# A change to a kernel

A Trainium2 kernel in raw Bass. Each change is traced through the code before it is run; then its result is given, and at the end why.

## The inputs

From the reference program:

~~~python
D_MODEL = 2048
BATCH = 1
SEQ = 256
DEPTH = 1
LRU_WIDTH = D_MODEL
LRU_HEADS = 16
LRU_HEAD_DIM = LRU_WIDTH // LRU_HEADS
CONV_W = 4
LRU_C = 8.0
HEAD_DIM = 128
N_Q_HEADS = 16
N_KV_HEADS = 4
GQA_GROUP = N_Q_HEADS // N_KV_HEADS
WINDOW = 128
ATTN_WIDTH = N_Q_HEADS * HEAD_DIM
KV_WIDTH = N_KV_HEADS * HEAD_DIM
N_BRANCHES = 2
C_IN = 2 * LRU_WIDTH + ATTN_WIDTH + 2 * KV_WIDTH + N_BRANCHES * D_MODEL
SPLITS = tuple(np.cumsum([LRU_WIDTH, LRU_WIDTH, ATTN_WIDTH, KV_WIDTH, KV_WIDTH]).tolist())
FFN_HIDDEN = int(math.ceil(8 * D_MODEL / 3 / 256) * 256)
N_MOD = 6
EPS = 1e-6
HYENA_WIDTH = 1024
CONV_WIDTH = 3
FILTER_EMB_DIM = 33
FILTER_HIDDEN = 64
DECAY_TARGET = 1e-2
FAST_DECAY_PCT = 0.3
SLOW_DECAY_PCT = 1.5
DECAY_SHIFT = 0.05
N_HEADS = 8
QK_NOPE_DIM = 128
QK_ROPE_DIM = 64
V_HEAD_DIM = 128
Q_LORA_RANK = 512
KV_LORA_RANK = 256
ROPE_THETA = 10000.0
Q_BLOCK = 128
ATTN_WIDTH_2 = N_HEADS * V_HEAD_DIM
MIX_WIDTH = HYENA_WIDTH + ATTN_WIDTH_2
D_FF = 5632
def setup_inputs(seed=0):
    out = dict(first_inputs(seed))
    for name, value in second_inputs(seed + 1).items():
        if name != "x":
            out[name + "_2"] = value
    return out
def setup_inputs(seed=0):
    import zlib
    import numpy as np
    out = dict(_drawn_inputs(seed))
    spreads = {}
    factors = {'norm1_g': 3.307,
     'b_in': 3.093,
     'conv_b': 3.752,
     'lru_ba': 8.0,
     'lru_bx': 8.0,
     'sinks': 6.008,
     'norm2_g': 3.456,
     'q_norm_gain_2': 7.015,
     'ffn_conv_b_2': 5.156,
     'filt_b1_2': 2.819}
    for name, (base, spread) in spreads.items():
        noise = np.random.default_rng([zlib.crc32(name.encode()), seed]).standard_normal(out[name].shape)
        drawn = base * np.exp(spread * noise) if base else spread * noise
        out[name] = __import__('jax').numpy.asarray(drawn.astype(out[name].dtype))
    for name, factor in factors.items():
        out[name] = (out[name] * factor).astype(out[name].dtype)
    return out
~~~

## The kernel

This version passes the check below. Parts that the changes do not touch are left out, as marked.

~~~python
from collections import defaultdict
from contextlib import ExitStack
import numpy as np
import concourse.bass as bass
import concourse.mybir as mybir
F32 = mybir.dt.float32
F32R = mybir.dt.float32r
ALU = mybir.AluOpType
ACT = mybir.ActivationFunctionType
AX = mybir.AxisListType
P = 128
S = 256
DM = 2048
KT = 16
# ... lines 15 to 18 left out
RING = 6
USLOTS = 5
UNIT = 1024
LOWS = 640
NU = 14
FOUR = NU // 2
WHOLE = 4 * FOUR
# ... lines 26 to 37 left out
        self.sem, self.by, self.n, self.after = sem, by, 0, {}
# ... lines 39 to 45 left out
    def last(self):
        return self.sem, self.n
# ... lines 48 to 56 left out
    def wait_ge(self, sem, v):
        if v > self.seen.get(id(sem), 0):
            self.e.wait_ge(sem, v)
            self.seen[id(sem)] = v
# ... lines 61 to 109 left out
def ring_plan():
# ... lines 111 to 131 left out
    for n, item in enumerate(halves(w), 2 * NU):
        plan.append(item)
        while ada and np.interp(n, *ADA_PACE) > 128 - len(ada):
# ... lines 135 to 150 left out
def gemm_order():
    g = [(("u", o), 16) for o in range(16)] + [(("kv", o), 16) for o in range(8)]
    g += [(("q", o), 16) for o in range(16)] + [(("gt", o), 16) for o in range(16)]
    for n in range(4):
        g += [(("ml", n), 16), (("lo", n), 16)]
    g += [((s, n), 16) for s in ("ma", "ao", "wo") for n in range(4)]
# ... lines 157 to 161 left out
    for j in range(2):
        g += [(("h1", j), 16), (("h2", j), 16)]
    g += [(("vn", n), 2) for n in range(2)] + [(("kn", h), 2) for h in range(8)] + [(("qn", h), 4) for h in range(8)]
    g += [(("qp", 0), 4)]
    for j in range(2, 8):
        g += [(("h1", j), 16), (("h2", j), 16)]
# ... lines 168 to 173 left out
MOVING = {"ml": 512, "lo": 512, "ma": 512, "ao": 512, "wo": 512, "fg": 512, "fu": 512, "fd": 512, "cq": 512, "ck": 320, "vn": 512, "qp": 512, "mx": 512, "gd": 512}
# ... lines 175 to 179 left out
BY_HALF = {("wo", 3), ("mx", 3), ("gd", 2, 3)}
# ... lines 181 to 187 left out
def banks_in_turn():
    banks, before, half, half_before, holder, n, m, halves_of = {}, {}, {}, {}, [None] * 4, 0, 0, [None] * 2
    for k, _ in ORDER:
        if k in GROUPS[0]:
# ... lines 192 to 194 left out
            continue
# ... lines 196 to 198 left out
        for tb, i in enumerate(own):
# ... lines 200 to 216 left out
BEGIN, NUNITS = units_of_gemms()
PLAN = ring_plan()
UNIT_OF = {}
for _i, _k in enumerate(PLAN):
    if _k[0] not in ("ada", "first"):
        UNIT_OF[_i] = WHOLE + len(UNIT_OF)
assert len(UNIT_OF) == NUNITS - WHOLE
ADA_END = {k[1]: i for i, k in enumerate(PLAN) if k[0] == "ada"}
# ... lines 225 to 230 stand in the diff
START = 4 * KT
HEADS_OF = [(2 * n, 2 * n + 1, 8 + 2 * n, 9 + 2 * n) for n in range(4)]
CONV = [1 + 9 * h // 4 for h in range(16)]
GATED = [c + 4 for c in CONV]
LAST = [GATED[4 * q + 3] for q in range(4)]
STEPS = LAST[3] + 8
def ramp_steps():
    out, begun, ready = [], 0, 0
    for j in range(KT):
        row = []
        while ready < min(j + 4, KT):
# ... lines 242 to 253 left out
def _program(nc, d, out, ctx):
# ... lines 255 to 261 left out
        return made + [sb(*views[-1])]
    def signal(name, by=1):
        s = Signal(ctx.enter_context(nc.semaphore("s_" + name)), by)
        signals.append(s)
        return s
    signals = []
    W = sb("W", [P, RING, 1024])
# ... lines 269 to 274 stand in the diff
    XB = [XB_[:, k, :] for k in range(KT)]
    RES = sb("RES", [P, 2, DM])
    G1 = sb("G1", [P, KT, S])
    G2 = sb("G2", [P, 4096])
    G3 = sb("G3", [P, 4160])
    ACC = sb("ACC", [P, 2, 1024])
    AP_ = sb("AP", [P, 2 * ADA_PARTS])
# ... lines 282 to 284 left out
    MOD = sb("MOD", [P, 96])
    SM = sb("SM", [P, 128])
    NS = sb("NS", [P, 120])
    AUX = sb("AUX", [P, 4 * S])
    SQ = [AUX[:, S * i:S * (i + 1)] for i in range(2)]
# ... lines 290 to 293 left out
    TT = [TTS[:, S * i:S * (i + 1)] for i in range(4)]
# ... lines 295 to 297 left out
    MB = [PS[i][:, :] for i in range(4, 8)]
# ... lines 299 to 304 left out
    def part(name, tb, n=0):
        c = 2 * sum(PARTS[k] for k in list(PARTS)[:list(PARTS).index(name)]) + tb * PARTS[name] + n
        return NS[:, c:c + 1]
    def parts(name):
        c = 2 * sum(PARTS[k] for k in list(PARTS)[:list(PARTS).index(name)])
        return NS[:, c:c + 2 * PARTS[name]].rearrange("p (b n) -> p b n", b=2)
    def scalars(name, kind):
        if kind == 0 and PARTS[name] == 1:
            c = 2 * sum(PARTS[k] for k in list(PARTS)[:list(PARTS).index(name)])
        else:
            c = 58 + 20 * kind + 2 * list(PARTS).index(name)
        return NS[:, c:c + 2]
    def by_half(x, tb):
        return x if tb is None else x[:, tb:tb + 1]
    def total(name, tb=None):
        return by_half(scalars(name, 0), tb)
    def rooted(name, tb=None):
        return by_half(scalars(name, 1), tb)
    def inverse_of(name, tb=None):
        return by_half(scalars(name, 2), tb)
    def event_of(name, tb=None):
        return name if tb is None else (name, tb)
# ... lines 327 to 333 left out
    SC = SM[:, 96:112]
# ... lines 335 to 358 left out
    XS = G2[:, :].rearrange("p (b n) -> p b n", b=2)
# ... lines 360 to 402 left out
    mm = signal("pe_gemm")
    crp = signal("pe_c_row")
    flp = signal("pe_filter")
    turned = signal("pe_turn")
# ... lines 407 to 413 left out
    hi = signal("act_hi")
# ... lines 415 to 423 left out
    xh = signal("act_x_hi")
    lra = signal("act_lru")
    ta = signal("act_temp")
# ... lines 427 to 431 left out
    lo = signal("dve_lo")
# ... lines 433 to 438 left out
    tv = signal("dve_temp")
    xl = signal("dve_x_lo")
# ... lines 441 to 448 left out
    BANK, TEMP, SQUARE = defaultdict(lambda: MB[0]), defaultdict(lambda: TT[0]), defaultdict(lambda: SQ[0])
# ... lines 450 to 467 left out
    def sync(e):
# ... lines 469 to 475 left out
        for n, kind in enumerate(PLAN):
# ... lines 477 to 480 left out
            if n >= RING:
                m = n - RING
                w.wait_ge(*(lo[UNIT_OF[m]] if m in UNIT_OF else adv[m]))
# ... lines 484 to 488 left out
            e.dma_start(W[:, n % RING, :], src).then_inc(*landed[n % RING](n))
    def pool(e):
        w = Waits(e)
        w.wait_ge(*loaded["cs"]["cs"])
        for u in range(WHOLE):
            n = KT * u // FOUR
            w.wait_ge(*landed[n % RING][n])
            if u >= len(WU):
                w.wait_ge(*mm["unit", u - len(WU)])
# ... lines 498 to 500 left out
        w.wait_ge(*landed[(START - 1) % RING][START - 1])
        w.wait_ge(*sl["kf", 7])
        e.dma_start(kf_dram, G1[:, :, :].rearrange("p a n -> p (a n)")).then_inc(*stored("kf"))
        w.wait_ge(*turned["x", 7])
# ... lines 505 to 511 left out
        def gate_row(g, s, row, name):
# ... lines 513 to 515 left out
            e.dma_start(gate_dram[g].rearrange("a (c p) -> p (a c)", p=P), MOD[:, c:c + 16],
# ... lines 517 to 524 left out
        w.wait_ge(*rs[("wo", 3)])
# ... lines 526 to 541 left out
        for tb in range(2):
# ... lines 543 to 546 left out
    def tensor(e):
        w = Waits(e)
        bg = Background()
        misc, spare = Ring([x[:, :] for x in PS[3:7]], BANK), Ring([x[:, :] for x in PS[0:3]], BANK)
# ... lines 551 to 561 left out
        def columns(n, last=False):
            u, c = divmod(done["column"], UNIT)
            done["column"] += n
            if c == 0:
                bg.step()
                if u < WHOLE:
                    w.wait_ge(*first[u % len(WU)][u])
                else:
                    w.wait_ge(*lo[u])
            elif c == LOWS and bg.width > 2:
                bg.step()
            if n == MOVING["ck"] and (last or c + 2 * n > UNIT):
                done["column"] = (u + 1) * UNIT
# ... lines 575 to 581 stand in the diff
                return mul(b, whi, X[kt], False, last)
            mul(b, whi, X[kt], first, False)
            return mul(b[:, S:2 * S], wlo, X[kt][:, 0:S], False, last)
        def free_bank(key):
            for before in BANK_BEFORE[key]:
                for event in freed(*before):
                    w.wait_ge(*event)
        def gemm(key, X, kts, ready=None):
            if key in IN_GROUP:
                return
            for j, kt in enumerate(kts):
                if j == 0:
                    free_bank(key)
                if ready:
                    w.wait_ge(*xl[ready, kt])
# ... lines 597 to 607 left out
        def moving(key, X, kts, ready=None, make=None, between=None, fourth=None):
            n = width(key)
            late, held = len(kts) - LATE if key in BY_HALF else len(kts), []
            for j, kt in enumerate(kts):
# ... lines 612 to 618 left out
                if ready:
                    w.wait_ge(*xl[ready, kt])
# ... lines 621 to 624 left out
                if j >= late:
# ... lines 626 to 628 left out
                    continue
# ... lines 630 to 638 left out
        def moving_pair(keys, X, name, turn_half, make):
# ... lines 640 to 642 left out
            for key in keys:
                free_bank(key)
                for kt in range(EARLY):
                    w.wait_ge(*xl[name, kt, 0])
# ... lines 647 to 649 left out
                    if key == keys[1] and kt == EARLY // 2 - 1:
                        for j in range(EARLY // 2):
                            turn_half(j, 1)
            for n, (kt, key, whi, wlo, names) in enumerate(held):
                w.wait_ge(*xl[name, kt])
# ... lines 655 to 659 left out
            for k in range(EARLY, KT, EARLY):
                for key in keys:
                    for kt in range(k, k + EARLY):
                        w.wait_ge(*xl[name, kt])
# ... lines 664 to 672 left out
        def first_tiles(begin, end):
            for t in range(begin, end):
                kt, o = divmod(t, NU)
                b, begins, ends = bank_of(("u", o))[:, o % 2 * S:(o % 2 + 1) * S], t < NU and o % 2 == 0, kt == KT - 1
# ... lines 677 to 686 left out
        def group(keys, X, name, turn_half, make, row):
# ... lines 688 to 690 left out
            for kt, key, whi, wlo, _ in sorted(held, key=lambda x: x[1] == keys[-1]):
# ... lines 692 to 696 left out
                w.wait_ge(*xl[name, kt, 0])
# ... lines 698 to 700 left out
            for n, (kt, key, whi, wlo, names) in enumerate(held):
# ... lines 702 to 706 left out
                w.wait_ge(*xl[name, kt])
# ... lines 708 to 712 left out
            for kt in range(EARLY, KT - 2):
                for what, i in RAMP_STEPS[kt]:
                    make(what, i)
                for key in keys:
                    w.wait_ge(*xl[name, kt])
# ... lines 718 to 723 left out
            for kt, key, whi, wlo, names in sorted(tiles((KT - 2, KT - 1)), key=lambda x: keys.index(x[1])):
                w.wait_ge(*xl[name, kt])
# ... lines 726 to 732 left out
        def turn(name, j, src, signal, until, event):
# ... lines 734 to 742 left out
            m.then_inc(*turned((name, j)))
        def turn_half_of(name, until, src, event):
            def make(j, tb):
                b, old = misc.take((name, j, tb), *until(j, tb))
                w.wait_ge(*old)
                w.wait_ge(*event(tb))
                for i in range(2):
                    c = (2 * j + i) * P
                    m = e.transpose(b[:, i * P:(i + 1) * P], src[:, tb, c:c + P], IDN[:, :])
                m.then_inc(*turned((name, j, tb)))
            return make
# ... lines 754 to 821 left out
        assert next(flt, None) is None and next(xt, None) is None
        misc = Ring(MB, BANK)
# ... lines 824 to 838 left out
        def v_turn(g):
# ... lines 840 to 842 left out
            for tb in range(2):
                m = e.transpose(b[:, tb * P:(tb + 1) * P], TEMP["v", g][:, tb * P:(tb + 1) * P], IDN[:, :])
            m.then_inc(*turned(("v", g)))
# ... lines 846 to 881 left out
        while bg.first:
# ... lines 883 to 885 left out
        def mg_turn(n):
            for j in range(2):
                b, old = misc.take(("mg", n, j), xl, ("mg", n, j))
# ... lines 889 to 893 left out
                        m = e.transpose(b[:, i * S + tb * P:i * S + tb * P + P], FH[:, tb, c:c + P], IDN[:, :])
                m.then_inc(*turned(("mg", n, j)))
        for n in range(4):
            moving(("ml", n), XA, ALLK)
            moving(("lo", n), XB, ALLK, "yl")
        bg.drain()
        for n in range(4):
# ... lines 901 to 907 stand in the diff
        def second_norm(what, i):
            if what == "begin" and i % 2 == 0:
                turn("h2", i // 2, XS, ta, ("h2", i + 1), [tv["xs2", i // 4, 1]])
        def f_turn(c):
            for j in range(2):
                b, old = misc.take(("f", c, j), xl, ("f", c, j))
                w.wait_ge(*old)
# ... lines 915 to 919 left out
                m.then_inc(*turned(("f", c, j)))
        def first_out(n):
            yield
            yield
            for j in (2 * n, 2 * n + 1):
                turn("xn", j, RES, xl, ("xn", 2 * j + 1), [rs["gf", n, 1]])
                yield
        for ci, ch in enumerate(CHUNKS):
            for c in HIDDEN[ci]:
                if c == 0:
                    moving_pair(PAIR, XA, "h2", turn_half, second_norm)
                    continue
# ... lines 932 to 940 left out
        while bg.first:
            bg.step()
        def row_of(name, signal=cp, until=None):
            b, old = misc.take(("row", name), signal, until or ("row", name))
            w.wait_ge(*old)
            w.wait_ge(*tv["diagonal", name])
            t = TEMP["diagonal", name]
# ... lines 948 to 950 left out
        def c_turn(j):
            src, n = (cq, j) if j < 2 else (ck, 0)
            b, old = misc.take(("c", j), xl, ("c", 2 * j + 1))
            w.wait_ge(*old)
            w.wait_ge(*tv["c", j // 2])
# ... lines 956 to 959 left out
            m.then_inc(*turned(("c", j)))
        def pe_turn():
# ... lines 962 to 966 left out
            m.then_inc(*turned("pe"))
        def q_turn(j):
# ... lines 969 to 975 left out
            m.then_inc(*turned(("qp", j)))
        def u_turn(j):
# ... lines 978 to 982 left out
            m.then_inc(*turned(("ut", j)))
# ... lines 984 to 1026 left out
        gemm(("h2", 1), XA, ALLK)
# ... lines 1028 to 1035 left out
        for j in range(2, 8):
# ... lines 1037 to 1043 left out
            gemm(("h2", j), XA, ALLK)
# ... lines 1045 to 1069 left out
        def y2_turn(j):
            b, old = misc.take(("y2", j), xl, ("mx", 2 * j + 1))
            w.wait_ge(*old)
            w.wait_ge(*tv["o", 1])
# ... lines 1074 to 1076 left out
            m.then_inc(*turned(("y2", j)))
# ... lines 1078 to 1088 left out
        def branches(what, i):
            if what == "begin":
# ... lines 1091 to 1094 left out
                if i == 11:
                    row_of("y", tv, ("mx", 15))
        turn_half = turn_half_of("hn", lambda j, tb: (xl, ("hn", 2 * j + 1, *(() if tb else (0,)))), RES,
                                 lambda tb: rs["h", 0, tb])
        for n in range(4):
            moving(("mx", n), XA, ALLK, "mx", branches if n == 0 else None, ahead(turn_half))
        def mixed(what, i):
            if what == "begin" and i % 2 == 0:
                turn("hn", i // 2, RES, xl, ("hn", i + 1), [rs["h", i // 4, 1]])
        group(GROUPS[-1], XA, "hn", turn_half, mixed, lambda: row_of("h"))
# ... lines 1105 to 1110 left out
        assert done["column"] == NUNITS * UNIT
    def scalar(e):
        w = Waits(e)
        bg, soon = Background(), Soon()
        squares = Ring(SQ, SQUARE)
        fed = [0]
        def copy(o, a):
            return e.activation(o, a, ACT.Copy)
# ... lines 1119 to 1130 stand in the diff
            if bg.width > 2:
                bg.step()
        def units(key, ready=False, part=slice(None)):
            if key in IN_GROUP:
                return
            for u in BEGIN[key][part]:
                boundary(u)
            if ready:
                soon.all()
        def group(keys, make, first=0):
            for j in range(KT):
# ... lines 1142 to 1144 left out
                if j % 2 == 0:
                    boundary(BEGIN[keys[0]][j // 2])
        def half(key, bias=None, scale=None):
            kw = {} if bias is None else {"bias": bias}
            kw |= {} if scale is None else {"scale": scale}
# ... lines 1150 to 1153 left out
        def square(name, i, acc, src, scale=None):
            kw = {} if scale is None else {"scale": scale}
# ... lines 1156 to 1161 left out
        def sum_root(name, o, n):
            w.wait_ge(*summed[name])
            w.wait_ge(*sv["eps"])
            e.activation(o, BANK["sum", name][:, 0:2], ACT.Sqrt, scale=1.0 / n, bias=EPSC).then_inc(*rt(name))
# ... lines 1166 to 1168 left out
        def root(name, n, tb=None):
# ... lines 1170 to 1175 left out
        def gained(X, kt, name, turns, j, i, gain):
            w.wait_ge(*turned[turns, j])
            e.activation(X[kt][:, 0:S], BANK[turns, j][:, i * S:(i + 1) * S], ACT.Identity,
                         scale=gain).then_inc(*xh((name, kt)))
        w.wait_ge(*loaded["pv"]["pv"])
        e.activation(SM[:, 0:16], pv("c", 0, 16), ACT.Silu).then_inc(*sl("c"))
        for i in range(4):
            w.wait_ge(*crp[i])
            copy(CROW[:, chunk(i)], CROW_BANKS[i][:, :]).then_inc(*sl(("crow", i)))
# ... lines 1185 to 1193 left out
        def filters():
            for n in range(4):
                yield
            for n in range(8):
                ch, a, f = n // 4, n // 2 % 2, n % 2
                w.wait_ge(*flp["kf", n])
                copy(kf[:, a, f, ch * 512:(ch + 1) * 512], BANK["kf", n]).then_inc(*sl(("kf", n)))
                yield
        def x_turns():
            w.wait_ge(*loaded["x"]["x"])
            for tb in range(2):
                token_square("x", tb, 0, RES[:, tb, :], XS[:, tb, :])
# ... lines 1206 to 1208 left out
            for n in range(2):
                for tb in range(2):
                    c = slice(1024 * n, 1024 * (n + 1))
                    e.activation(XS[:, tb, c], RES[:, tb, c], ACT.Copy, scale=inverse_of("x", tb)).then_inc(
                        *xs(("x", n, tb)))
            yield
            for j in range(8):
                w.wait_ge(*turned["x", j])
                both = XAf[:, 1024 * j:1024 * (j + 1)].rearrange("p (k n) -> p k n", k=2)
                copy(both[:, :, S:2 * S], BANK["x", j].rearrange("p (k n) -> p k n", k=2)).then_inc(*cp(("x", j)))
                yield
        def h_made(i):
            w.wait_ge(*sv["sc1", i])
            w.wait_ge(*cp["x", i // 2])
            e.activation(xt_[i], xt_[i], ACT.Identity, scale=SC[:, i:i + 1], bias=MOD[:, 2 * i:2 * i + 1]).then_inc(*hx(i))
            w.wait_ge(*hx[i])
            copy(XA[i][:, 0:S], xt_[i]).then_inc(*xh(("h", i)))
        fed[0] = WHOLE
# ... lines 1227 to 1245 left out
        def modulated(what, i):
            if what == "begin":
                w.wait_ge(*mm[("wo", 3)])
                w.wait_ge(*turned["h2", i // 2])
                src = BANK["h2", i // 2][:, i % 2 * S:(i % 2 + 1) * S]
                kw = {"scale": SC[:, i:i + 1], "bias": MOD[:, 48 + i:49 + i]}
                e.activation(XA[i][:, 0:S], src, ACT.Identity, **kw).then_inc(*xh(("h2", i)))
                w.wait_ge(*xl["h2", i - 4])
                e.activation(TEMP["h2", i], src, ACT.Identity, **kw).then_inc(*ta(("h2", i)))
# ... lines 1255 to 1288 left out
        def split(X, kt, src, name, signal, event):
            w.wait_ge(*signal[event])
            copy(X[kt][:, 0:S], src).then_inc(*xh((name, kt)))
# ... lines 1292 to 1296 left out
        def v_turn(g):
            w.wait_ge(*turned["v", g])
            copy(vtok[:, :, g * P:(g + 1) * P],
                 BANK["v", g][:, 0:S].rearrange("p (b n) -> p b n", b=2)).then_inc(*cp(("v", g)))
# ... lines 1301 to 1305 left out
        def head(h):
# ... lines 1307 to 1318 left out
            copy(PT[h % 2], BANK["p", h][:, 0:384]).then_inc(*ptc(("a", h)))
            yield
            w.wait_ge(*pvp["a", h])
            copy(QT[:, h, :], BANK["o", h][:, 0:S]).then_inc(*oc(("a", h)))
# ... lines 1323 to 1328 left out
        while bg.first:
            bg.step()
        for o in range(16):
            units(("gt", o))
            half(("gt", o), bias=pv("b_in", 16 + o))
            t = TEMP["gt", o]
# ... lines 1335 to 1341 left out
        for n in range(4):
            units(("ml", n))
            gate(("ml", n), n, FH)
            units(("lo", n), True)
        bg.drain()
        def mg_high(n):
# ... lines 1348 to 1350 left out
            for j in range(2):
                k = 4 * n + 2 * j
                w.wait_ge(*turned["mg", n, j])
                copy(XA_[:, k:k + 2, 0:S], BANK["mg", n, j].rearrange("p (k n) -> p k n", k=2)).then_inc(*xh(("mg", n, j)))
        for n in range(4):
            w.wait_ge(*mm[("lo", 3)])
            for i, u in enumerate(BEGIN["ma", n]):
# ... lines 1358 to 1361 left out
        for n in range(4):
            units(("ao", n), True)
# ... lines 1364 to 1374 left out
        def squares_of(name, n, key):
            w.wait_ge(*el["ao", 15])
# ... lines 1377 to 1380 left out
        for n in range(3):
            units(("wo", n), True)
            soon.add(squares_of("r1", n, ("wo", n)))
        root_table()
        def h2_half(tb, kts):
            w.wait_ge(*mm[("wo", 3), "half"])
            w.wait_ge(*xl["mg", 15])
            w.wait_ge(*md[6])
            w.wait_ge(*md[7])
            w.wait_ge(*sv["sc2"])
            for i in kts:
                w.wait_ge(*turned["h2", i // 2, tb])
# ... lines 1393 to 1398 stand in the diff
        units(key, True, slice(-3))
        w.wait_ge(*el["ao", 15])
        w.wait_ge(*rs[key, 0])
        token_square("r1", 0, 3, RES[:, 0, chunk(3)], JUNK)
        root("r1", DM, 0)
        boundary(rest[0])
        boundary(rest[1])
# ... lines 1406 to 1411 left out
        for i, u in enumerate(BEGIN[PAIR[0]][:PAIR_STEPS]):
# ... lines 1413 to 1433 left out
        def f_high(c, ci):
            yield
            yield
            w.wait_ge(*mm[("fd", ci - 1, 3) if ci else ("ao", 3)])
            for j in range(2):
                k = 4 * (c - HIDDEN[ci].start) + 2 * j
                w.wait_ge(*turned["f", c, j])
                copy(XB_[:, k:k + 2, 0:S], BANK["f", c, j].rearrange("p (k n) -> p k n", k=2)).then_inc(*xh(("f", c, j)))
        for ci, ch in enumerate(CHUNKS):
            for c in HIDDEN[ci]:
                if c:
                    units(("fg", c))
                    w.wait_ge(*turned["f", c - 1, 1])
                else:
                    w.wait_ge(*xl["h2", 15])
# ... lines 1449 to 1451 left out
                if c == 0:
                    for u in BEGIN[PAIR[0]][PAIR_STEPS:]:
# ... lines 1454 to 1461 left out
        def by_tokens(key, o, name):
# ... lines 1463 to 1465 left out
            w.wait_ge(*turned["h2", 7])
# ... lines 1467 to 1479 left out
        def scaled(X, kt, name, i):
            w.wait_ge(*tv[name, i])
            copy(X[kt][:, 0:S], TEMP[name, i]).then_inc(*xh((name, kt)))
        def row_of(name, o):
            w.wait_ge(*summed["row", name])
            copy(o, BANK["row", name][:, 0:S]).then_inc(*cp(("row", name)))
# ... lines 1486 to 1490 left out
        def u_turn(j):
            w.wait_ge(*turned["ut", j])
            copy(utok[:, :, j * P:(j + 1) * P],
                 BANK["ut", j][:, 0:S].rearrange("p (b n) -> p b n", b=2)).then_inc(*cp(("ut", j)))
        def v_out(n):
            w.wait_ge(*mm[("vn", n)])
            w.wait_ge(*md[11])
            for tb in range(2):
                copy(vt2[:, tb, chunk(n)], bank_of(("vn", n), tb)).then_inc(
                    *ea(*([("vn", n)] if tb else [("vn half", n)])))
        def head2(h):
# ... lines 1502 to 1518 left out
            copy(PT2[h % 3], BANK["p2", h]).then_inc(*ptc(("b", h)))
# ... lines 1520 to 1551 left out
        for j in range(2, 8):
            units(("h1", j))
            half(("h1", j))
            if j == 2:
                for i in range(2):
                    w.wait_ge(*turned["qp", i])
                    copy(QP[:, 2 * i:2 * i + 2, :].rearrange("p a n -> p (a n)"), BANK["qp", i]).then_inc(*cp(("qp", i)))
# ... lines 1559 to 1564 left out
        def spectrum():
            w.wait_ge(*pvp["b", 7])
            for ch in range(2):
                for f in range(2):
                    for a in range(2):
                        w.wait_ge(*ufp[ch, f, a])
                        copy(UF[:, a, f, ch * 512:(ch + 1) * 512], BANK["uf", ch, f, a]).then_inc(*ufa((ch, f, a)))
# ... lines 1572 to 1620 left out
        def hn_half(tb, kts):
            for i in kts:
                w.wait_ge(*turned["hn", i // 2, tb])
                e.activation(XA[i][:, tb * P:(tb + 1) * P], BANK["hn", i // 2, tb][:, i % 2 * P:(i % 2 + 1) * P],
                             ACT.Identity, scale=pv("pre_ffn_gain_2", i)).then_inc(*xh(("hn", i, tb)))
# ... lines 1626 to 1636 left out
        rest = BEGIN[key][-3:]
# ... lines 1638 to 1652 left out
        for ci, ch in enumerate(CHUNKS):
            for j, hh in enumerate(ch):
                if hh == 1:
                    boundary(BEGIN["gg", 2][0])
# ... lines 1657 to 1666 left out
            for n in range(4):
                key = ("gd", ci, n)
                if key in BY_HALF:
# ... lines 1670 to 1674 left out
                    for u in BEGIN[key][-3:]:
# ... lines 1676 to 1679 left out
                    continue
# ... lines 1681 to 1685 left out
        assert fed[0] == NUNITS
    def vector(e):
        w = Waits(e)
        bg, soon = Background(), Soon()
        temps = Ring(TT, TEMP)
        done = {"entry": 0}
        convs = [0]
        def tt(o, a, b, op):
            return e.tensor_tensor(o, a, b, op)
        def stt(o, a, s, b, op0, op1):
            return e.scalar_tensor_tensor(out=o, in0=a, scalar=s, in1=b, op0=op0, op1=op1)
        def ts(o, a, s1, s2, op0, op1=None):
            return e.tensor_scalar(o, a, s1, None, op0) if s2 is None else e.tensor_scalar(o, a, s1, s2, op0, op1)
# ... lines 1699 to 1707 stand in the diff
                return
            _, s, j, half = PLAN[n]
            modulation(n, half, ADA_PARTS * (s % 2) + 2 * j + half)
        def modulation(n, half, c):
            src = W[:, n % RING, :]
            w.wait_ge(*landed[n % RING][n])
            w.wait_ge(*sl["crow", 3])
            e.scalar_tensor_tensor(out=src, in0=src, scalar=1.0, in1=ACC[:, half, :], op0=ALU.mult, op1=ALU.mult,
                                   accum_out=AP_[:, c:c + 1]).then_inc(*adv(n))
        def feed(upto):
            while done["entry"] < len(PLAN):
                n = done["entry"]
                while n not in UNIT_OF:
                    n += 1
                if UNIT_OF[n] >= upto:
                    return
                for m in range(done["entry"], n + 1):
                    entry(m)
                done["entry"] = n + 1
        def mod_sum(s):
            w.wait_ge(*adv[ADA_END[s]])
            a = AP_[:, ADA_PARTS * (s % 2):ADA_PARTS * (s % 2 + 1)].rearrange("p (j h) -> p j h", h=2)
            c = slice(8 * s, 8 * s + 8)
            tt(MOD[:, c], a[:, :, 0], a[:, :, 1], ALU.add).then_inc(*md())
            w.wait_ge(*md.last())
            tt(MOD[:, c], MOD[:, c], pv("ada_b", 8 * s, 8), ALU.add).then_inc(*md(s))
        def boundary(u):
# ... lines 1735 to 1741 stand in the diff
        def units(key, ready=False, part=slice(None)):
            if key in IN_GROUP:
                return
            for u in BEGIN[key][part]:
                boundary(u)
            if ready:
                soon.all()
        def group(keys, make, first=0):
            for j in range(KT):
# ... lines 1751 to 1753 left out
                if j % 2 == 0:
                    boundary(BEGIN[keys[0]][j // 2])
        def out_of(key, o, scale=None):
            w.wait_ge(*eh[key])
            b, t = bank_of(key), half_of(key)
            if scale is None:
# ... lines 1760 to 1769 left out
        def add_parts(name, tb=None):
            w.wait_ge(*sqr[name, 1 if tb is None else tb, PARTS[name] - 1])
            src = parts(name) if tb is None else parts(name)[:, tb, :]
            e.tensor_reduce(total(name, tb), src, AX.X, ALU.add).then_inc(*sqa(event_of(name, tb)))
        def invert(name, tb=None):
            w.wait_ge(*rt[event_of(name, tb)])
            e.reciprocal(inverse_of(name, tb), rooted(name, tb)).then_inc(*iv(event_of(name, tb)))
        def diagonal(name, stat, inverse):
# ... lines 1778 to 1781 left out
            ts(t[:, 0:P], IDN[:, :], inverse[:, 0:1], None, ALU.mult).then_inc(*tv())
            ts(t[:, P:2 * P], IDN[:, :], inverse[:, 1:2], None, ALU.mult).then_inc(*tv(("diagonal", name)))
        def low(X, kt, name, turns, j, i, gain):
            w.wait_ge(*xh[name, kt | 1])
            stt(X[kt][:, S:2 * S], BANK[turns, j][:, i * S:(i + 1) * S], gain, X[kt][:, 0:S].bitcast(F32),
                ALU.mult, ALU.subtract).then_inc(*xl((name, kt)))
# ... lines 1788 to 1792 left out
        def filter_arg(i):
# ... lines 1794 to 1799 left out
            ts(arg, BANK["layer", i][r, 0:S], bias, freq, ALU.add, ALU.mult).then_inc(*fv(("layer", i)))
            mg = 12582912.0
            w.wait_ge(*fv.last())
            ts(t1, arg, 1.0 / (2 * np.pi), mg, ALU.mult, ALU.add).then_inc(*fv())
            w.wait_ge(*fv.last())
            ts(t1, t1, -mg, None, ALU.add).then_inc(*fv())
# ... lines 1806 to 1812 left out
            ts(arg, arg, 3.1415925, -3.1415925, ALU.min, ALU.max).then_inc(*fv(("arg", i)))
# ... lines 1814 to 1819 left out
        def filters():
            for n in range(4):
# ... lines 1822 to 1824 left out
                tt(pq[:, 0, tb, chunk(ch)], BANK["ps", n], win[:, tb, chunk(ch)], ALU.mult).then_inc(*fv(("s", n)))
                w.wait_ge(*flp["d", n])
                tt(pq[:, 1, tb, chunk(ch)], BANK["pd", n], win[:, tb, chunk(ch)], ALU.mult).then_inc(*fv(("d", n)))
                yield
        def h_scale(kt):
            w.wait_ge(*adv[FIRST_END[kt]])
            for i in range(2):
                c, n = 2 * kt + i, (FRONT_ENTRIES * kt + 2 * i) % (2 * ADA_PARTS)
                stt(MOD[:, c:c + 1], AP_[:, n:n + 1], pv("ada_b", c), AP_[:, n + 1:n + 2], ALU.add, ALU.add).then_inc(
                    *md(*([("f", kt)] if i else [])))
            w.wait_ge(*md["f", kt])
            stt(SC[:, kt:kt + 1], MOD[:, 2 * kt + 1:2 * kt + 2], 1.0, pv("norm1_g", kt), ALU.add,
                ALU.mult).then_inc(*sv(("sc1", kt)))
        def h_low(i):
            w.wait_ge(*xh["h", i])
            w.wait_ge(*mm["h", i])
            tt(XA[i][:, S:2 * S], xt_[i], XA[i][:, 0:S].bitcast(F32), ALU.subtract).then_inc(*xl(("h", i)))
# ... lines 1842 to 1856 left out
        def scale_of(g, first, name):
            w.wait_ge(*md[first // 8])
            w.wait_ge(*md[first // 8 + 1])
            stt(SC, MOD[:, first:first + 16], 1.0, pv(g, 0, 16), ALU.add, ALU.mult).then_inc(*sv(name))
# ... lines 1861 to 1872 left out
        ts(SP, lp[0], 8.0, None, ALU.mult).then_inc(*sv())
        ts(SN, lp[0], -8.0, None, ALU.mult).then_inc(*sv("sp"))
# ... lines 1875 to 1877 left out
        def conv4(h):
# ... lines 1879 to 1883 left out
            ts(Y[:, h, :], s[:, 0:S], taps[0], pv("conv_b", h), ALU.mult, ALU.add).then_inc(*cv())
# ... lines 1885 to 1926 left out
        def head(h):
# ... lines 1928 to 1939 left out
            ts(x[:, 0:2], x[:, 0:2], pv("sinks", h), -1.0, ALU.max, ALU.mult).then_inc(*at_(("mask", h)))
# ... lines 1941 to 1947 left out
            ts(p[:, 0:P], p[:, 0:P], x[:, 2:3], None, ALU.mult).then_inc(*at_())
            ts(p[:, P:P + S], p[:, P:P + S], x[:, 3:4], None, ALU.mult).then_inc(*at_(("norm", h)))
# ... lines 1950 to 1957 left out
        while bg.first:
            bg.step()
        def split(X, kt, src, name):
            yield
            w.wait_ge(*xh[name, kt])
            tt(X[kt][:, S:2 * S], src, X[kt][:, 0:S].bitcast(F32), ALU.subtract).then_inc(*xl((name, kt)))
        w.wait_ge(*lrv["scan", 15])
        for o in range(16):
            units(("gt", o))
            t, old = temps.take(("gt", o), xl, ("yl", o))
# ... lines 1968 to 1977 left out
        for n in range(4):
            units(("ml", n))
            w.wait_ge(*(el[("lo", n - 1), 1] if n else xl["yl", 15]))
            biased(("ml", n), n, FH)
            units(("lo", n), True)
            w.wait_ge(*mm[("lo", n)])
            for tb in range(2):
                w.wait_ge(*fn[("ml", n), tb])
                tt(M[:, tb, chunk(n)], FH[:, tb, :], bank_of(("lo", n), tb), ALU.mult).then_inc(*el((("lo", n), tb)))
        bg.drain()
        for n in range(4):
            for i, u in enumerate(BEGIN["ma", n]):
# ... lines 1990 to 1992 left out
            for o in HEADS_OF[n]:
                w.wait_ge(*xl["ya", o])
            biased(("ma", n), 4 + n, GM[:, :, chunk(n)])
        def mg_low(n):
            yield
            yield
            for j in range(2):
                k = 4 * n + 2 * j
                w.wait_ge(*xh["mg", n, j])
                tt(XA_[:, k:k + 2, S:2 * S], BANK["mg", n, j].rearrange("p (k n) -> p k n", k=2),
                   XA_[:, k:k + 2, 0:S].bitcast(F32), ALU.subtract).then_inc(*xl(("mg", k), ("mg", k + 1), ("mg", n, j)))
        for n in range(4):
            key = ("ao", n)
            units(key, True)
            w.wait_ge(*mm[key])
            w.wait_ge(*(turned["mg", n - 1, 1] if n else el[("lo", 3), 1]))
# ... lines 2009 to 2011 left out
            for tb in range(2):
                w.wait_ge(*el[key, tb])
                tt(FH[:, tb, :], FH[:, tb, :], M[:, tb, chunk(n)], ALU.add).then_inc(
                    *el(("mg", n, tb), *([("ao", 15)] if (n, tb) == (3, 1) else [])))
# ... lines 2016 to 2032 left out
        for n in range(3):
            units(("wo", n), True)
            w.wait_ge(*loaded["row1"]["row1"])
            residual(("wo", n), n, ROW1)
        def share(n, tb):
            ts(XS[:, tb, chunk(n)], RES[:, tb, chunk(n)], inverse_of("r1", tb), None, ALU.mult).then_inc(
                *tv(("xs2", n, tb)))
        def shares(n):
            if n < 4:
                for tb in range(2):
                    share(n, tb)
# ... lines 2044 to 2050 stand in the diff
        rest = BEGIN[key][-3:]
        units(key, True, slice(-3))
        gated(key, 3, ROW1, 0)
        gated_in(key, 3, (0,))
        add_parts("r1", 0)
        w.wait_ge(*xl["h", 15])
        scale_of("norm2_g", 64, "sc2")
        invert("r1", 0)
        w.wait_ge(*iv["r1", 0])
        w.wait_ge(*el["ao", 15])
        share(0, 0)
        for i in range(EARLY):
            temps.take(("h2", i), xl, ("h2", i))
# ... lines 2064 to 2078 left out
        def modulated(what, i):
            if what == "begin":
                if i % 4 == 0:
                    shares(i // 4 + 1)
                temps.take(("h2", i), xl, ("h2", i))
            else:
                w.wait_ge(*ta["h2", i])
                tt(XA[i][:, S:2 * S], TEMP["h2", i], XA[i][:, 0:S].bitcast(F32), ALU.subtract).then_inc(*xl(("h2", i)))
        for i, u in enumerate(BEGIN[PAIR[0]]):
# ... lines 2088 to 2091 left out
        def first_out(n):
# ... lines 2093 to 2099 left out
            for j in (2 * n, 2 * n + 1):
                for i in range(2):
                    low(XA, 2 * j + i, "xn", "xn", j, i, pv("pre_mix_gain_2", 2 * j + i))
                yield
        def first_norms():
# ... lines 2105 to 2109 left out
            ts(rooted("g"), total("f"), EPS / DM, EPS * EPS, ALU.mult, ALU.add).then_inc(*sv())
# ... lines 2111 to 2119 left out
            w.wait_ge(*turned["xn", 7])
            w.wait_ge(*sqr["g", 1, 3])
            for tb in range(2):
                ts(RES[:, tb, :], RES[:, tb, :], inverse_of("f", tb), None, ALU.mult).then_inc(*rs(("x1", tb)))
        def f_low(c, ci):
            yield
            yield
            for j in range(2):
                k = 4 * (c - HIDDEN[ci].start) + 2 * j
                w.wait_ge(*xh["f", c, j])
                tt(XB_[:, k:k + 2, S:2 * S], BANK["f", c, j].rearrange("p (k n) -> p k n", k=2),
                   XB_[:, k:k + 2, 0:S].bitcast(F32), ALU.subtract).then_inc(
                       *xl((("f", ci), k), (("f", ci), k + 1), ("f", c, j)))
# ... lines 2133 to 2149 left out
        def scaled_begin(src, gain, inv, name, i):
            t, old = temps.take((name, i), xl, (name, i))
            w.wait_ge(*old)
            stt(t, src, gain, inv, ALU.mult, ALU.mult).then_inc(*tv((name, i)))
        def scaled_end(X, kt, name):
            w.wait_ge(*xh[name, kt])
            tt(X[kt][:, S:2 * S], TEMP[name, kt], X[kt][:, 0:S].bitcast(F32), ALU.subtract).then_inc(*xl((name, kt)))
# ... lines 2157 to 2160 left out
        def conv3(key, ins, o, wname, bname, j, n, by=None):
# ... lines 2162 to 2170 left out
            ts(o, s[:, 0:S], pv(wname, j), pv(bname, j), ALU.mult, ALU.add).then_inc(*cv())
# ... lines 2172 to 2179 left out
        for name, key in (("k", "ck"), ("q", "cq")):
# ... lines 2181 to 2183 left out
            for tb in range(2):
                ts(x[:, tb, :], x[:, tb, :], inverse_of(name, tb), None, ALU.mult).then_inc(
# ... lines 2186 to 2214 left out
        def head2(h):
# ... lines 2216 to 2220 left out
            ts(x[:, 0:2], x[:, 0:2], -SC2, None, ALU.mult).then_inc(*at_(("max2", h)))
# ... lines 2222 to 2236 left out
        w.wait_ge(*turned["pe"])
# ... lines 2238 to 2243 left out
        w.wait_ge(*xl["xn", 15])
# ... lines 2245 to 2258 left out
        for tb in range(2):
# ... lines 2260 to 2270 left out
        def spectrum():
            w.wait_ge(*loaded["kf"]["kf"])
            w.wait_ge(*pvp["b", 7])
            for ch in range(2):
                c = slice(ch * 512, (ch + 1) * 512)
                for f in range(2):
# ... lines 2277 to 2286 left out
                    tt(vv, prod[:, 0, :], vv, ALU.subtract).then_inc(*hv(("uf", ch, f)))
# ... lines 2288 to 2298 left out
        for j in range(7):
            if j == 3:
                add_parts("o")
            if j == 5:
                invert("o")
                w.wait_ge(*iv["o"])
                for tb in range(2):
                    c = slice(tb * P, (tb + 1) * P)
                    ts(QN[:, :, c], QN[:, :, c], inverse_of("o", tb), None, ALU.mult).then_inc(*tv(("o", tb)))
# ... lines 2308 to 2355 left out
        def hn_low(tb, kts):
            c = slice(tb * P, (tb + 1) * P)
            for i in kts:
                w.wait_ge(*xh["hn", i | 1, tb])
                stt(XA[i][:, S + tb * P:S + (tb + 1) * P], BANK["hn", i // 2, tb][:, i % 2 * P:(i % 2 + 1) * P],
                    pv("pre_ffn_gain_2", i), XA[i][:, c].bitcast(F32), ALU.mult, ALU.subtract).then_inc(
                        *xl(("hn", i) if tb else ("hn", i, tb)))
        for n in range(3):
            if n:
                units(("mx", n))
            w.wait_ge(*tv["mx", 15])
# ... lines 2367 to 2440 left out
        for tb in range(2):
# ... lines 2442 to 2465 left out
    BANK.default_factory = TEMP.default_factory = SQUARE.default_factory = None
# ... lines 2467 to 2495 left out
def constants():
# ... lines 2497 to 2510 left out
    lo, hi = np.log(1e-2) / 1.5, np.log(1e-2) / 0.3
# ... lines 2512 to 2597 left out
~~~

## The check

Each version is built for the chip and then run in the instruction-level simulator with its race detector on. The run must end, and the outputs must be finite and agree with the reference within bounds. A version can fail by a data race, a semaphore race, a deadlock, NaN or inf, wrong values, a read of memory that it has not written, or a refusal by the build. The simulator fills memory that was never written with NaN and refuses most reads of bytes that still belong to an earlier tile.

## Change 1, to the kernel above

~~~diff
--- before.py
+++ after.py
@@ -225,6 +225,19 @@
 ADA_SUM = {}
 for _s in range(4, 12):
     ADA_SUM.setdefault(max(UNIT_OF[i] for i in range(ADA_END[_s]) if i in UNIT_OF) + 1, []).append(_s)
+EXTRA = BEGIN["wo", 3][4:]
+def place(u):
+    return u if u < EXTRA[0] else u - len(EXTRA)
+BEFORE = {}
+for _u in range(WHOLE, NUNITS):
+    _p = place(_u) - USLOTS
+    BEFORE[_u] = None if _u in EXTRA else _p if _p < EXTRA[0] else _p + len(EXTRA)
+def fed_until(u):
+    more = max(0, min(len(EXTRA), u - (EXTRA[0] - USLOTS - 1)))
+    v = min(u + USLOTS, NUNITS)
+    while v < min(u + USLOTS + more, NUNITS) and (BEFORE[v] is None or BEFORE[v] < u):
+        v += 1
+    return v
 FIRST_END = {k[1]: i for i, k in enumerate(PLAN) if k[0] == "first"}
 ADA_PARTS = 16
 GATE_ROWS = {"g1": 32, "g2": 80}
@@ -269,6 +282,11 @@
     WH, WHf = overlay(("WH", [P, USLOTS, UNIT], F32R), ("WHf", [P, USLOTS, UNIT], F32))
     WL, WLf = overlay(("WL", [P, USLOTS, UNIT], F32R), ("WLf", [P, USLOTS, UNIT], F32))
     WU = [x[:, i, :] for x in (WHf, WLf) for i in range(USLOTS)]
+    def slot(u, low):
+        if u in EXTRA:
+            i = 4 * EXTRA.index(u) + 2 * low
+            return XB_[:, i:i + 2, :].rearrange("p k n -> p (k n)")
+        return (WL if low else WH)[:, place(u) % USLOTS, :]
     XA_, XAf = overlay(("XA", [P, KT, 512], F32R), ("XAf", [P, 8192], F32))
     XA = [XA_[:, k, :] for k in range(KT)]
     XB_, XBf = overlay(("XB", [P, KT, 512], F32R), ("XBf", [P, 8192], F32))
@@ -575,7 +593,7 @@
             ends = [("unit", u)] if done["column"] == (u + 1) * UNIT else []
             if u < WHOLE:
                 return WU[u % len(WU)][:, c:c + n], None, ends
-            return WH[:, u % USLOTS, c:c + n], WL[:, u % USLOTS, c:c + n], ends
+            return slot(u, False)[:, c:c + n], slot(u, True)[:, c:c + n], ends
         def pair(b, X, kt, whi, wlo, first=False, last=False, narrow_first=False):
             if narrow_first:
                 mul(b[:, S:2 * S], wlo, X[kt][:, 0:S], False, False)
@@ -901,7 +919,7 @@
             moving(("ma", n), XA, ALLK)
         for n in range(4):
             moving(("ao", n), XB, ALLK, "ya", fourth=(lambda: mg_turn(n - 1)) if n else None)
-        turn_half = turn_half_of("h2", lambda j, tb: (ta, ("h2", 2 * j + 1, tb)), XS, lambda tb: tv["xs2", 0, tb])
+        turn_half = turn_half_of("h2", lambda j, tb: (xl, ("h2", 2 * j + 1)) if tb else (ta, ("h2", 2 * j + 1, 0)), XS, lambda tb: tv["xs2", 0, tb])
         for n in range(4):
             moving(("wo", n), XA, ALLK, "mg", between=ahead(turn_half),
                    fourth=(lambda: mg_turn(3)) if n == 0 else None)
@@ -1119,12 +1137,11 @@
         def high(u):
             n = ENTRY[u]
             w.wait_ge(*landed[n % RING][n])
-            if u >= USLOTS:
-                w.wait_ge(*mm["unit", u - USLOTS])
-            copy(WH[:, u % USLOTS, :], W[:, n % RING, :]).then_inc(*hi(u))
+            w.wait_ge(*(mm["ao", 3] if u in EXTRA else mm["unit", BEFORE[u]]))
+            copy(slot(u, False), W[:, n % RING, :]).then_inc(*hi(u))
         def boundary(u):
             bg.step()
-            while fed[0] < min(u + USLOTS, NUNITS):
+            while fed[0] < fed_until(u):
                 high(fed[0])
                 fed[0] += 1
             soon.step()
@@ -1393,6 +1410,8 @@
                 src, c = BANK["h2", i // 2, tb][:, i % 2 * P:(i % 2 + 1) * P], slice(tb * P, (tb + 1) * P)
                 kw = {"scale": SC[:, i:i + 1], "bias": MOD[:, 48 + i:49 + i]}
                 e.activation(XA[i][:, c], src, ACT.Identity, **kw).then_inc(*xh(("h2", i, tb)))
+                if tb:
+                    continue
                 e.activation(TEMP["h2", i][:, c], src, ACT.Identity, **kw).then_inc(*ta(("h2", i, tb)))
         key = ("wo", 3)
         rest = BEGIN[key][-3:]
@@ -1699,9 +1718,8 @@
         def entry(n):
             if n in UNIT_OF:
                 u = UNIT_OF[n]
-                s = u % USLOTS
                 w.wait_ge(*hi[u])
-                tt(WL[:, s, :], W[:, n % RING, :], WH[:, s, :].bitcast(F32), ALU.subtract).then_inc(*lo(u))
+                tt(slot(u, True), W[:, n % RING, :], slot(u, False).bitcast(F32), ALU.subtract).then_inc(*lo(u))
                 return
             if PLAN[n][0] == "first":
                 modulation(n, n % 2, n % (2 * ADA_PARTS))
@@ -1735,7 +1753,7 @@
             bg.step()
             for s in ADA_SUM.get(u, ()):
                 mod_sum(s)
-            feed(min(u + USLOTS, NUNITS))
+            feed(fed_until(u))
             soon.step()
             if bg.width > 2:
                 bg.step()
@@ -2044,7 +2062,13 @@
         def h2_low(tb, kts):
             c = slice(tb * P, (tb + 1) * P)
             for i in kts:
-                w.wait_ge(*ta["h2", i, tb])
+                if tb:
+                    w.wait_ge(*xh["h2", i | 1, 1])
+                    ts(TEMP["h2", i][:, c], BANK["h2", i // 2, 1][:, i % 2 * P:(i % 2 + 1) * P], SC[:, i:i + 1],
+                       MOD[:, 48 + i:49 + i], ALU.mult, ALU.add).then_inc(*tv())
+                    w.wait_ge(*tv.last())
+                else:
+                    w.wait_ge(*ta["h2", i, tb])
                 tt(XA[i][:, S + tb * P:S + (tb + 1) * P], TEMP["h2", i][:, c], XA[i][:, c].bitcast(F32),
                    ALU.subtract).then_inc(*xl(("h2", i) if tb else ("h2", i, tb)))
         key = ("wo", 3)
~~~

### Trace

1. The hunks in order.
 - Globals: `EXTRA = BEGIN["wo", 3][4:]`, `place`, `BEFORE`, `fed_until`.
 - `slot(u, low)`: an EXTRA unit goes to pairs of `XB_` tiles, any other to `WH`/`WL` at `place(u) % USLOTS`.
 - Tensor: the weight slices come from `slot`.
 - Tensor: `turn_half` for "h2" names, for tb = 1, `xl ("h2", 2j+1)` instead of `ta` as the release event of its bank.
 - Scalar: `high` waits on `mm["ao", 3]` or `mm["unit", BEFORE[u]]`; `boundary` uses `fed_until`.
 - Scalar `h2_half`: for tb = 1 the second activation, into TEMP, is dropped.
 - Vector `entry`: writes `slot(u, True)`; `boundary` uses `fed_until`.
 - Vector `h2_low`: for tb = 1 it makes TEMP itself from the PSUM bank.

2. Size of EXTRA. `("wo", 3)` has 16 k-tiles of 512 columns, so 8192 columns, or 8 units of 1024 if it begins on a unit edge. `[4:]` then leaves 4 units. `slot` gives i = 4·index + 2·low: index 0 takes tiles 0-1 and 2-3, index 3 takes 12-13 and 14-15. That fills all 16 tiles of `XB_`, each slot 2·512 = 1024 columns. `XB_[:, i:i+2, :]` is contiguous, so the rearrange gives [P, 1024], equal to UNIT. A longer BEGIN list would reach past tile 15; 8 fits exactly, and `rest = BEGIN[key][-3:]` agrees with a list of that kind.

3. Numbers for `BEFORE` and `place`. Let E = EXTRA[0], so EXTRA is E..E+3. For u = E-1, `_p` = E-6, below E. For u = E+4, place = E, `_p` = E-5. For E+8, place = E+4 and `_p` = E-1. For E+9, `_p` = E, not below E, so BEFORE = E+4, whose place is E: slots agree mod 5. The first non-extra units have `_p` = WHOLE-5 and so on, which are `mm["unit", ...]` of the whole units 23..27.

4. Do the early units still wait correctly? WHOLE = 4·7 = 28. The old code waited on `mm["unit", u-5]` for every u ≥ 5; for u = 28 that was unit 23. `place(28) - 5` is 23 as well. The whole units use `WU`, ten buffers: unit 23 uses WU[3], which is WH slot 3, and 28 % 5 = 3. WL slot 3 is WU[8], held by unit 18, earlier on the same PE. This is unchanged.

5. `fed_until`. For u ≤ E-6, more = 0 and v = u+5. For u = E-5, more = 1: v starts at E, limit E+1; BEFORE[E] is None, so v = E+1. For u = E-4: v starts at E+1, limit E+3; both E+1 and E+2 are extra, so E+3. For u = E-3: E+2, limit E+5: E+2 and E+3 pass; BEFORE[E+4] = E-5, less than E-3, so v reaches E+5. For u = E-2: start E+3, more = 4, limit E+7: E+4, E+5 (BEFORE E-4), E+6 (BEFORE E-3) pass, v = E+7. For u = E-1: limit E+8; E+7 has BEFORE E-2, passes. For u = E: limit E+9; E+8 has BEFORE E-1, passes. For u = E+1: start E+6, limit E+10; E+9 has BEFORE E+4, not below E+1, so v = E+9. At u = E+5 BEFORE[E+9] = E+4 is below, v = E+10 = u+5. No unit is asked for before the PE passes its predecessor, so the feed does not wait on a later unit. Does the sequence go backwards at any u? At E+4 v starts at E+9 and stays; nothing below that. The final boundary gives NUNITS, since v is min(u+5, NUNITS) at least.

6. Can the early feeding of EXTRA deadlock? At boundary E-5 scalar issues `high(E)`, which waits on `mm["ao", 3]`. E-4 is `BEGIN["wo", 3][0]` (index 4 is E), so E-5 is the last unit of `("wo", 2)`, after "ao". Tensor runs all four "ao" groups before "wo", and the scalar `soon` work for "ao" precedes. `mm["ao", 3]` therefore needs only units up to the end of ao,3, already fed. The DMA ring needs `lo[UNIT_OF[m]]` of entry n-6; entries are released in order by vector, whose `fed_until` matches scalar's. ADA entries between are handled by vector in `feed` in turn. No circle appears here.

7. Who else uses `XB_` at that time? `ao` moves XB under "ya"; `mm["ao", 3]` comes after its last read, as matmuls complete in program order. The vector writes of `slot(u, True)` come after `hi[u]`, which follows `mm["ao", 3]`. Writers after: `f_high` writes XB only after `w.wait_ge(*mm[("fd", ci - 1, 3) if ci else ("ao", 3)])`. For ci = 0 this asks only for ao,3, not for the `wo,3` units now in XB. What orders `f_high` of chunk 0 after the PE's read of EXTRA? It copies `BANK["f", c, j]` after `turned["f", c, j]`; that transpose is issued on PE after `wo,3`'s matmuls, as f derives from the fg/fu gemms over XA "h2". The h2 pair follows `moving(("wo", 3))` on the PE queue; MATMULs start and complete in program order, as the Trainium skill's TensorE page states, so `turned["f", ...]` implies wo,3 read its weights. LDWEIGHTS may be pulled ahead, but never later. Here the weights are the moving operand in any case. Closed.

8. Is XB read or written elsewhere between? `XBf` is overlaid on it, and a view of XBf (scratch) may exist in lines left out, such as JUNK or row buffers; the printed lines do not say. `XS` is G2, `FH`, `GM`, `M` are not printed as XB. `squares_of` and `token_square("r1", ..., JUNK)` use JUNK, whose place is left out.

9. The `h2_low` path, tb = 1. `ts(TEMP, BANK["h2", i // 2, 1][...], SC, MOD[48+i])` gives src·SC + MOD, the same as ACT Identity with scale and bias. One PSUM input, two [P, 1] fp32 scalars: legal for VectorE. Its waits: `xh["h2", i | 1, 1]`, for i even the odd partner, so both ACT reads of that bank for the pair have finished. This keeps ACT and DVE apart in the bank. SC was made by vector; was "sc2" waited by vector? ACT's `w.wait_ge(*sv["sc2"])` precedes its xh, so xh implies it. MOD 48.. comes through md[6] and md[7] waits of ACT, likewise.

10. Does the wait on `xh["h2", i | 1, 1]` deadlock? ACT emits tb = 1 for kts i and i+1 without any wait on vector's low for the same i, and `turned["h2", j, 1]` from PE needs only bank freedom. If `kts` were split inside a pair the event would still come from the next call, but the calls are left out; `EARLY // 2` pairs on PE suggest even lots.

11. TEMP slot reuse. `temps.take(("h2", i), xl, ("h2", i))` names the slot for i in range(EARLY); TT has four slots. The old wait on the taken temp is discarded, and earlier ordering lay with ACT: tb = 0 writes `TEMP[..][:, 0:P]`, unchanged. For tb = 1, the DVE writes columns P:2P. Previous users of these temps were on DVE or read by DVE/ACT/PE before; ACT's `h2_half` waits `xl["mg", 15]` and `xl` orders. Within h2, if EARLY = 4 each i owns a slot, and the later `modulated` ACT write waits `xl["h2", i - 4]`, which is the DVE's final read. Closed with EARLY = 4, as `i - 4` requires.

12. PE bank reuse: the `turn_half` event for tb = 1 is now `xl ("h2", 2j+1)`. This is the release event of the `misc` ring: the next taker of that bank waits for it. The last DVE read of the bank is the `ts` for i = 2j+1, before its `tt` which increments xl; ts for 2j precedes and is waited through `tv.last()`. Released events of MB banks: four banks; after the `take`s for tb = 1 of j = 0, 1, the later `second_norm` turn for j = 4 needs `xl("h2", 1)`. The PE waits for vector's h2_low of tb 1, i = 1, which needs no later PE work of that kind. In `moving_pair` the PE already waits `xl[name, kt]`.

13. The signal counts. `ta` loses the events ("h2", i, 1); other waits on them: only the old `turn_half` and `h2_low`, both changed. `tv()` anonymous increments are by one engine; `tv.last()` returns the current count. The `tv["xs2", ...]` events keep their build-time counts as long as issue order is the program order.

14. Does the bank race with an accumulating PE gemm? MB banks are for misc transposes only. The `slot` dtype: `XB_` is F32R like WH, and `.bitcast(F32)` is applied for the subtraction to a rearranged AP, as elsewhere with slices. ACT `copy` into F32R rounds as before.

15. Weighing. No fault closes as certain. The riskiest new access is the write of wo,3 weights into `XB_`, closed before by `mm["ao", 3]` and after by the PE order behind `turned["f", ...]`. What stays open are the left-out scratch views of XB, the key under which `mm` holds "ao, 3", which other printed lines use as `mm[("ao", 3)]`, the same tuple, and `xl` coverage of TEMP's earlier users. The forecast is that the version passes.

Verdict before the run: it passes the check (chance of passing: 77 in 100).

### Result

The version passed the check. It also gave the right result on a Trainium2 chip.

## Why change 1 passed

A near version failed with a data race:

~~~text
PsumBankConflict: PSUM bank conflict (core 0): Activation READ(PS6) and the earlier DVE READ(PS6) both use PSUM bank 6, partitions 0-31, and nothing orders them: the earlier instruction is DVE instruction #969 and engine Activation is only synchronized with DVE instructions through #966.
[cut]
~~~

From that version to this one:

~~~diff
--- before.py
+++ after.py
@@ -2064,9 +2064,8 @@
             for i in kts:
                 if tb:
-                    w.wait_ge(*turned["h2", i // 2, 1])
+                    w.wait_ge(*xh["h2", i | 1, 1])
                     ts(TEMP["h2", i][:, c], BANK["h2", i // 2, 1][:, i % 2 * P:(i % 2 + 1) * P], SC[:, i:i + 1],
                        MOD[:, 48 + i:49 + i], ALU.mult, ALU.add).then_inc(*tv())
                     w.wait_ge(*tv.last())
-                    w.wait_ge(*xh["h2", i, 1])
                 else:
                     w.wait_ge(*ta["h2", i, tb])
~~~

The version holds. The change moves the tb = 1 copy of `TEMP["h2", i]` from ACT to DVE, so one transposed bank `BANK["h2", i // 2, 1]` is now read by two engines: ACT for `XA[i][:, c]`, DVE by the new `ts`. Each bank holds two tiles, i and `i | 1`. The line `w.wait_ge(*xh["h2", i | 1, 1])` makes DVE wait until ACT has finished the odd tile. ACT runs the two in order, so both its reads of that bank are done.

The near version waited only for `turned["h2", i // 2, 1]` before the `ts`; `xh["h2", i, 1]` came after it and could not order that `ts` against ACT's reads of the bank; nothing else did. The message shows this: Activation reads PS6, DVE instruction #969 read it, and Activation is synchronized with DVE only through #966. The message names no source line, but the two versions differ only in the waits around the `ts` of `h2_low`, so the pair is that `ts` and an `activation` of `h2_half`.

The deciding rule is the skill page's: two engines must not touch one bank and quadrant at once, two reads included; the checker reports such a pair when nothing orders the two. Reuse is covered by the `xl ("h2", 2j+1)` event that the next taker of the bank waits for. No chip run of the near version is shown; the passing one gave the right result on a Trainium2 chip.

The trace in hindsight. Step 9 decided it: the wait on `xh["h2", i | 1, 1]` ends both ACT reads before the DVE read; step 12 covers reuse.

Step 14, "MB banks are for misc transposes only", is false: `row_of` also takes a `misc` bank, waited for through `summed["row", name]`.

Step 5, "No unit is asked for before the PE passes its predecessor", is false: `BEFORE[v] < u` compares unit numbers; PE progress is enforced by `mm["unit", BEFORE[u]]` inside `high`.

Step 10, "`turned["h2", j, 1]` from PE needs only bank freedom", is false: `make` in `turn_half_of` also waits on `event(tb)`, here `tv["xs2", 0, 1]`, which vector's `share(0, 1)` raises.

Step 15 ranked the XB write riskiest; the near failure lay in the shared bank. Steps 8, 10 and 11 leaned on left-out lines (scratch views, `kts`, `EARLY`); the pass shows no conflict in the simulated run.

To carry over. When work on a PSUM bank moves to a second engine, check that it is ordered against every read the first engine makes of that bank in the same quadrant, neighbouring tiles included, because two reads also collide.
